# A change to a kernel

A Trainium2 kernel in raw Bass for eight cores. Each change is traced through the code before it is run; then its result is given, and at the end why.

## The inputs

From the reference program:

~~~python
D_MODEL = 2048
BATCH = 4
SEQ = 2048
DEPTH = 1
CHUNK = 64
N_PAST_CHUNKS = 8
BAND = (N_PAST_CHUNKS + 1) * CHUNK
ATTN_WIDTH = D_MODEL // 2
ATTN_HEAD_DIM = 64
ATTN_HEADS = ATTN_WIDTH // ATTN_HEAD_DIM
MAX_REL = 4 * CHUNK
REC_WIDTH = D_MODEL - ATTN_WIDTH
REC_HEAD_DIM = 128
REC_HEADS = REC_WIDTH // REC_HEAD_DIM
MIX_WIDTH = ATTN_WIDTH + REC_WIDTH
IN_PROJ_WIDTH = 3 * ATTN_WIDTH + 4 * REC_WIDTH
D_FF = ((8 * D_MODEL // 3 + 255) // 256) * 256
ALPHA = (2 * DEPTH) ** 0.25
BETA = (8 * DEPTH) ** -0.25
EPS = 1e-5
N_MOD = 6
def setup_inputs(seed: int = 0) -> dict:
    key = jax.random.key(seed)
    ks = jax.random.split(key, 20)
    f32 = jnp.float32
    nrm = lambda k, shape, s: jax.random.normal(k, shape, f32) * s
    return {
        "x": nrm(ks[0], (BATCH, SEQ, D_MODEL), 1.0),
        "c": nrm(ks[1], (BATCH, D_MODEL), 1.0),
        "w_ada": nrm(ks[2], (DEPTH, D_MODEL, N_MOD * D_MODEL), 0.5 * D_MODEL ** -0.5),
        "b_ada": nrm(ks[3], (DEPTH, N_MOD * D_MODEL), 0.01),
        "w_in": nrm(ks[4], (DEPTH, D_MODEL, IN_PROJ_WIDTH), D_MODEL ** -0.5),
        "rel_bias": nrm(ks[5], (DEPTH, ATTN_HEADS, 2 * MAX_REL + 1), 0.1),
        "attn_norm_g": 1.0 + nrm(ks[6], (DEPTH, ATTN_WIDTH), 0.02),
        "lb_logits": nrm(ks[7], (DEPTH + 1, REC_WIDTH), 0.1),
        "gnorm_g": 1.0 + nrm(ks[8], (DEPTH, REC_HEAD_DIM), 0.02),
        "w_o": nrm(ks[9], (DEPTH, MIX_WIDTH, D_MODEL), BETA * MIX_WIDTH ** -0.5),
        "ln1_g": 1.0 + nrm(ks[10], (DEPTH, D_MODEL), 0.02),
        "ln1_b": nrm(ks[11], (DEPTH, D_MODEL), 0.01),
        "w_ffn_in": nrm(ks[12], (DEPTH, D_MODEL, 2 * D_FF), D_MODEL ** -0.5),
        "w_ffn_out": nrm(ks[13], (DEPTH, D_FF, D_MODEL), BETA * D_FF ** -0.5),
        "ln2_g": 1.0 + nrm(ks[14], (DEPTH, D_MODEL), 0.02),
        "ln2_b": nrm(ks[15], (DEPTH, D_MODEL), 0.01),
    }
~~~

## The kernel

This version passes the check below. Parts that the changes do not touch are left out, as marked.

~~~python
import numpy as np
import concourse.bass as bass
import concourse.mybir as mybir
from concourse.bass_utils import run_bass_kernel_spmd
F32 = mybir.dt.float32
BF16 = mybir.dt.bfloat16
AF = mybir.ActivationFunctionType
ALU = mybir.AluOpType
AX = mybir.AxisListType
D = 2048
SEQ = 2048
NB = 4
# ... lines 13 to 18 left out
KB = 1024
class Sig:
# ... lines 21 to 25 left out
    def inc(self, ins, *event, by=1):
        ins.then_inc(self.h, by)
        self.n += by
        self.table[(self.name,) + event] = self.n
    def at(self, *event):
        if self.table["final"]:
            return self.table[(self.name,) + event]
        return 1
# ... lines 34 to 58 left out
    for ga in range(4):
# ... lines 60 to 67 left out
    bank, before, last, i = {}, {}, {}, 0
# ... lines 69 to 72 left out
        before[name] = last.get(b)
# ... lines 74 to 93 left out
def emit_program(table):
# ... lines 95 to 106 left out
    biasd = dt("biastab", [16, 128, 640], F32, kind="ExternalInput").ap()
# ... lines 108 to 119 left out
    RING, CONST, OT, HT, W = 0, 48 * KB, 67 * KB, 99 * KB, 163 * KB
    def sb(name, off, shape, dtype):
        return nc.alloc_sbuf_tensor_at("sb_" + name, shape, dtype, offset=BASE + off)
    con = [CONST]
    def const(name, shape, dtype):
        n = 2 if dtype == BF16 else 4
        for d_ in shape[1:]:
            n *= d_
        t = sb(name, con[0], shape, dtype)
        con[0] += (n + 31) // 32 * 32
        assert con[0] <= OT, con[0] - OT
        return t
    slot16 = [sb("slot%d" % i, RING + i * 16 * KB, [128, 16, 512], BF16) for i in range(3)]
    slot8 = [sb("half%d" % i, RING + i * 8 * KB, [128, 16, 256], BF16) for i in range(6)]
    ringE = [sb("ringE%d" % i, RING + i * 4 * KB, [128, 4, 512], BF16) for i in range(12)]
    ident_f = const("ident_f", [128, 128], F32)
    ident_b = const("ident_b", [128, 128], BF16)
    valid = const("valid", [128, NT], F32)
    modfm = const("modfm", [128, 96], F32)
    modT = const("modT", [128, 128], F32)
    epst = const("epst", [128, 1], F32)
    onec = const("onec", [128, 1], F32)
    lbt = const("lbt", [128, 8], F32)
    homl = const("homl", [128, 8], F32)
    lbh = const("lbh", [128, 8], F32)
    nq = const("nq", [128, 8], F32)
    c_f = const("c_f", [128, 16], F32)
    c_act = const("c_act", [128, 16], BF16)
    bada = const("bada", [128, 96], F32)
    lbl = const("lbl", [128, 16], F32)
    st6 = [const("st6_%d" % i, [128, 4, 6], F32) for i in range(8)]
    mvt = [const("mv_%d" % i, [128, 2], F32) for i in range(8)]
    sdt = [const("sd_%d" % i, [128, 1], F32) for i in range(8)]
    rst = [const("rs_%d" % i, [128, 1], F32) for i in range(8)]
    nmt = [const("nm_%d" % i, [128, 1], F32) for i in range(8)]
    smt = [const("smt_%d" % i, [128, 8], F32) for i in range(8)]
    nmx = const("nmx", [128, 2, 4], F32)
    ssum = const("ssum", [128, 2, 4], F32)
    oss = const("oss", [128, 4], F32)
    ott = const("ott", [128, 4], F32)
    oxx = const("oxx", [128, 4], F32)
    oln = const("oln", [128, 4], F32)
    ors = const("ors", [128, 4], F32)
    gex = const("gex", [128, 2], F32)
    dd = const("dd", [128, 2, 4], F32)
    G4 = [const("G4_%d" % i, [128, 2, 4], F32) for i in range(2)]
    e0 = [const("e0_%d" % i, [128, 2], F32) for i in range(2)]
    ssR = [const("ssR%d" % i, [128, 8], F32) for i in range(2)]
    lnR = const("lnR", [128, 8], F32)
    rsR = [const("rsR%d" % i, [128, 8], F32) for i in range(2)]
    junk = const("junk", [128, 2, 128], BF16)
    MIX = con[0]
    attn_t = const("attn_t", [128, 1024], F32)
    Sh = [const("Sh%d" % i, [128, 256], F32) for i in range(4)]
    V_ = sb("V_", MIX, [128, 256], F32)
    tmpS = sb("tmpS", MIX + KB, [128, 256], F32)
    Sbf = [sb("Sbf%d" % i, MIX + 2 * KB + i * 512, [128, 256], BF16) for i in range(2)]
    tok = [sb("tok%d" % i, MIX + 3 * KB + i * 512, [128, 256], BF16) for i in range(2)]
    cmask = const("cmask", [128, 128], F32)
    gng_t = const("gng_t", [128, 128], F32)
    atsb = [const("atsb%d" % i, [128, 256], BF16) for i in range(2)]
    onb2 = [const("onb2_%d" % i, [128, 256], BF16) for i in range(2)]
    mrow = const("mrow", [128, 512], BF16)
    big_r = const("big_r", [128, 128], F32)
    one_r = const("one_r", [128, 128], BF16)
    h2row = [sb("h2row%d" % i, MIX + i * 4 * KB, [128, 2048], BF16) for i in range(2)]
    jrow = sb("jrow", MIX + 8 * KB, [128, 2048], BF16)
    rb1 = sb("rb1", MIX, [128, 2048], F32)
    assert MIX + 12 * KB <= OT
    hT = [sb("hT%d" % i, HT + i * 16 * KB, [128, 16, 512], BF16) for i in range(4)]
    oT = sb("oT", OT, [128, 16, TOK], BF16)
    xb = [sb("xb%d" % i, OT + i * 8 * KB, [128, 2048], F32) for i in range(4)] + \
         [sb("xb%d" % (4 + i), HT + (32 + i * 8) * KB, [128, 2048], F32) for i in range(4)]
    xrow = {T: xb[T] for T in range(8)}
    xrow.update({8: xb[0], 9: xb[1], 10: xb[6], 11: xb[7], 12: xb[0], 13: xb[1], 14: xb[0], 15: xb[1]})
    S1bc = sb("S1bc", OT + 16 * KB, [128, 2048], F32)
    SH1bc = sb("SH1bc", OT + 24 * KB, [128, 2048], F32)
    hth = [sb("hth%d" % i, W + i * 4 * KB, [128, 2, 512], F32) for i in range(2)]
    hln = [sb("hln%d" % i, W + (8 + i * 4) * KB, [128, 2, 512], F32) for i in range(2)]
    hbb = [sb("hbb%d" % i, W + (16 + i * 4) * KB, [128, 2, 512], F32) for i in range(2)]
    hkh = [sb("hkh%d" % i, W + (24 + i * 2) * KB, [128, 2, 512], BF16) for i in range(2)]
    hkt = [sb("hkt%d" % i, W + (28 + i * 2) * KB, [128, 4, 256], BF16) for i in range(2)]
    hisb = [sb("hisb%d" % i, W + (32 + i * 4) * KB, [128, 8, 256], BF16) for i in range(2)]
    hrow = sb("hrow", W + 40 * KB, [128, 2048], BF16)
    ATT = [HT, W]
# ... lines 205 to 211 stand in the diff
    o_sb = sb("o_sb", W + 41 * KB, [128, 4, 64], F32)
    o_sq = sb("o_sq", W + 42 * KB, [128, 4, 64], F32)
    onb = [sb("onb%d" % i, W + 43 * KB + i * 512, [128, 256], BF16) for i in range(2)]
    isb = sb("isb", HT, [128, 8, 1024], BF16)
    th = sb("th", HT + 16 * KB, [128, 2, 512], F32)
    lnf = sb("lnf", HT + 20 * KB, [128, 2, 512], F32)
    bb = sb("bb", HT + 24 * KB, [128, 2, 512], F32)
    cc = sb("cc", HT + 28 * KB, [128, 2, 512], F32)
    gate = [sb("gate%d" % i, W + (8 + i * 4) * KB, [128, 4, 256], F32) for i in range(2)]
    sq = sb("sq", W + 16 * KB, [128, 2, 512], F32)
    ep = sb("ep", W + 20 * KB, [128, 2, 512], F32)
    nkT = [sb("nkT%d" % i, W + (24 + i * 2) * KB, [128, 2, 512], BF16) for i in range(2)]
    qtT = [sb("qtT%d" % i, W + (28 + i * 2) * KB, [128, 2, 512], BF16) for i in range(2)]
    t1 = [sb("t1_%d" % i, W + (32 + i * 4) * KB, [128, 4, 256], F32) for i in range(2)]
    x1all = sb("x1p", HT, [128, 8, 2048], F32)
    x1 = [x1all[:, (T + 4) % 8, :] for T in range(8)]
    g1bc = sb("g1bc", W, [128, 2048], F32)
    ln1g_t = sb("ln1g_t", W + 8 * KB, [128, 2048], F32)
    ln1b_t = sb("ln1b_t", W + 16 * KB, [128, 2048], F32)
    S2bc = sb("S2bc", W + 24 * KB, [128, 2048], F32)
    SH2bc = sb("SH2bc", W + 32 * KB, [128, 2048], F32)
    ztmp = [sb("ztmp%d" % i, W + 40 * KB + i * 2 * KB, [128, 512], F32) for i in range(2)]
    h2T = sb("h2T", OT, [128, 16, TOK], BF16)
    actall = sb("actT", HT, [128, 44, TOK], BF16)
    actT = [actall[:, (j + 16) % 44, :] for j in range(44)]
    sgb = [sb("sgb%d" % i, W + 40 * KB + i * 2 * KB, [128, 512], F32) for i in range(2)]
    adaX = sb("adaX", HT, [128, 16, 512], BF16)
    g2bc = sb("g2bc", W + 24 * KB, [128, 2048], F32)
    ln2g_t = sb("ln2g_t", OT, [128, 2048], F32)
    ln2b_t = sb("ln2b_t", OT + 8 * KB, [128, 2048], F32)
    zt = [sb("zt%d" % i, OT + 16 * KB + i * 2 * KB, [128, 512], F32) for i in range(8)]
    rb = [sb("rb0", W + 32 * KB, [128, 2048], F32), rb1]
    tmpy = sgb
    lowb = [nc.alloc_psum_tensor("pp_ps%d" % i, [128, 512], F32) for i in range(2)]
    S3 = nc.alloc_psum_tensor("pp_S", [128, 1536], F32)
    H3 = nc.alloc_psum_tensor("pp_H", [128, 1536], F32)
    ps = [lowb[0][:], lowb[1][:]] + [S3[:, i * 512:(i + 1) * 512] for i in range(3)] + [H3[:, i * 512:(i + 1) * 512] for i in range(3)]
    psb = [p.bitcast(BF16) for p in ps]
    psP = H3[:].bitcast(BF16)[:, 0:2048].rearrange("p (b c) -> p b c", b=2)[:, :, 0:640]
    def sig(name):
        return Sig(nc, name, table)
    consts = sig("consts")
    mconsts = sig("mconsts")
    w16_in = [sig("w16_in%d" % i) for i in range(3)]
    w8_in = [sig("w8_in%d" % i) for i in range(6)]
# ... lines 257 to 263 stand in the diff
    x1_in = [sig("x1_in%d" % i) for i in range(8)]
    ln1g_in = sig("ln1g_in")
    ln1b_in = sig("ln1b_in")
    ln2g_in = sig("ln2g_in")
    ln2b_in = sig("ln2b_in")
    g1_in = sig("g1_in")
    g2_in = sig("g2_in")
    S2_in = sig("S2_in")
    SH2_in = sig("SH2_in")
    x1_out = [sig("x1_out%d" % i) for i in range(8)]
    z_in = [sig("z_in%d" % i) for i in range(8)]
    z_out = [sig("z_out%d" % i) for i in range(8)]
    row_in = [sig("row_in%d" % i) for i in range(2)]
    o_out = [sig("o_out%d" % i) for i in range(2)]
    p_const = sig("p_const")
    pe_unit = sig("pe_unit")
    pe_tr = sig("pe_tr")
    pe_s = sig("pe_s")
    pe_pt = sig("pe_pt")
    pe_o = sig("pe_o")
    pe_at = sig("pe_at")
    pe_ds = sig("pe_ds")
    pe_w2 = sig("pe_w2")
    a_const = sig("a_const")
    a_ev = sig("a_ev")
    a_ln = sig("a_ln")
    a_rs = sig("a_rs")
    a_norm = sig("a_norm")
    a_h = sig("a_h")
    a_mod = sig("a_mod")
    a_exp = sig("a_exp")
    a_pt = sig("a_pt")
    a_oT = sig("a_oT")
    a_gate = sig("a_gate")
    a_sbf = sig("a_sbf")
    a_sq = sig("a_sq")
    a_ss = sig("a_ss")
    a_h2 = sig("a_h2")
    a_sg = sig("a_sg")
    v_const = sig("v_const")
    v_ev = sig("v_ev")
    v_mod = sig("v_mod")
    v_st = sig("v_st")
    v_mv = sig("v_mv")
    v_rs = sig("v_rs")
    v_h = sig("v_h")
    v_ln = sig("v_ln")
    v_add = sig("v_add")
    v_max = sig("v_max")
    v_on = sig("v_on")
    v_gate = sig("v_gate")
    v_nk = sig("v_nk")
    v_tok = sig("v_tok")
    v_state = sig("v_state")
    v_at = sig("v_at")
    v_o = sig("v_o")
    v_z1 = sig("v_z1")
    v_x1 = sig("v_x1")
    v_mu = sig("v_mu")
    v_h2 = sig("v_h2")
    v_act = sig("v_act")
    v_z = sig("v_z")
    v_out = sig("v_out")
    w_ada_v = w_ada.rearrange("(k p) n -> p k n", p=128)
    w_in_v = w_in.rearrange("(k p) n -> p k n", p=128)
    w_o_v = w_o.rearrange("(k p) n -> p k n", p=128)
    w_f1_v = w_f1.rearrange("(k p) n -> p k n", p=128)
    w_f2_v = w_f2.rearrange("(k p) n -> p k n", p=128)
    mflat = mscr.rearrange("a b -> (a b)")
    C_Q, C_K, C_V, C_QB, C_F, C_I, C_G = 0, 1024, 2048, 3072, 4096, 5120, 6144
    ADA_SLOT = {i: (i + 1) % 3 for i in range(8)}
    def ada_slot(nb):
        return ADA_SLOT[nb] if nb < 8 else (1 if nb == 19 else 2)
    def ada_place(nb):
        return (adaX, adaX_in) if nb >= 20 else (slot16[ada_slot(nb)], w16_in[ada_slot(nb)])
    def mod_row(which):
        return mflat[which * 2048:(which + 1) * 2048].unsqueeze(0).to_broadcast([128, 2048])
    def evac(name):
        s_ = v_ev if on_dve(name) else a_ev
        return s_, s_.at(*name)
    def pool_prog(g):
# ... lines 345 to 351 left out
        def load(sem, dst, d0, wd, src, s0, *event):
            for k0 in range(0, 16, 4):
                sem.inc(g.dma_start(out=dst[:, k0:k0 + 4, d0:d0 + wd], in_=src[:, k0:k0 + 4, s0:s0 + wd]), *event, by=16)
        def after(*unit):
            g.wait_ge(pe_unit.h, pe_unit.at(*unit))
        def load_ada(nb):
            if 3 <= nb < 8:
                after("A", nb - 3)
            elif nb == 19:
                after("V", 3, 15)
            elif nb == 20:
                g.wait_ge(v_h2.h, v_h2.at("d", 5))
            elif nb >= 8:
# ... lines 365 to 384 left out
        def load_fq(gr):
            if gr == 0:
                after("A", 19)
            elif gr == 1:
# ... lines 389 to 416 left out
        load_q(0)
        load_ada(10)
        load_v(0)
        load_ada(11)
        load_k(1)
        load_v(1)
        load_q(1)
        load_ada(12)
        load_ada(13)
        load_k(2)
        load_ada(14)
        load_q(2)
        load_ada(15)
        load_v(2)
        load_ada(16)
        load_k(3)
        load_q(3)
        load_ada(17)
        load_v(3)
        load_ada(18)
        after("A", 18)
        load(w16_in[2], slot16[2], 0, 512, w_in_v, C_I, "im", 0)
        after("Q", 3, 1, 1)
        after("K", 3, 3, 1)
        load(w16_in[0], slot16[0], 0, 512, w_in_v, C_I + 512, "im", 1)
        load_ada(19)
        load_fq(0)
        load_g(0)
        load_g(1)
        load_fq(1)
        load_fq(2)
        load_g(2)
        load_fq(3)
        load_g(3)
        after("QB", 2, 3, 1)
        load_wo(0, 1, "wo", 0)
        after("QB", 3, 3, 1)
        load_wo(1, 2, "wo", 1)
        after("G", 3, 15)
        load_wo(2, 0, "wo", 2)
        after("wo", 0, 3)
        load_wo(3, 1, "wo", 3)
        after("wo", 1, 7)
        load_wo(0, 2, "wo", 0, "again")
        for j2 in range(22):
            if j2 in (4, 6, 8, 10):
                load_ada(18 + j2 // 2)
            load_f1(j2)
        for n in range(44):
            nb, g4 = n // 11, n % 11
            if n < 12:
                after("f1", 39 + 2 * (n // 4), 1, "u")
            else:
                nbo, go = (n - 12) // 11, (n - 12) % 11
                if go < (10 if nbo == 2 else 9):
                    g.wait_ge(pe_w2.h, pe_w2.at(nbo, max(go, 1)))
                else:
                    after("f2", nbo, 7)
            i = (n + 4) % 12
            ringE_in[i].inc(g.dma_start(out=ringE[i][:], in_=w_f2_v[:, 4 * g4:4 * g4 + 4, nb * 512:(nb + 1) * 512]), n, by=16)
    def sp_prog(s):
        for d_, s_ in ((c_f, cfm), (lbl, lbfm), (ident_f, identd), (bada, badafm), (valid, validd)):
            consts.inc(s.dma_start(out=d_[:], in_=s_), "first", by=16)
        def x_load(T):
            x_in[T % 8].inc(s.dma_start(out=xrow[T][:], in_=xs[T * 128:(T + 1) * 128, :]), T, by=16)
        for T in range(8):
            x_load(T)
        for d_, s_ in ((cmask, cmaskd), (gng_t, gng), (attn_t, attng)):
            mconsts.inc(s.dma_start(out=d_[:], in_=s_), "all", by=16)
        s.wait_ge(a_mod.h, a_mod.at("T1"))
        mod_out[0].inc(s.dma_start(out=mscr[0:32, :], in_=modT[0:32, :]), "all", by=16)
        s.wait_ge(mod_out[0].h, mod_out[0].at("all"))
        s.wait_ge(pe_tr.h, pe_tr.at("x", 3, 3))
        S1_in.inc(s.dma_start(out=S1bc[:], in_=mod_row(1)), "row", by=16)
        SH1_in.inc(s.dma_start(out=SH1bc[:], in_=mod_row(0)), "row", by=16)
        x_load(8)
        x_load(9)
        s.wait_ge(pe_tr.h, pe_tr.at("x", 7, 3))
        x_load(10)
        x_load(11)
# ... lines 497 to 509 stand in the diff
        s.wait_ge(pe_o.h, pe_o.at("a", 3, 15, 1))
        g1_in.inc(s.dma_start(out=g1bc[:], in_=mod_row(2)), "row", by=16)
        def x1_load(T):
            x1_in[T].inc(s.dma_start(out=x1[T], in_=xs[1024 + T * 128:1024 + (T + 1) * 128, :]), "x", by=16)
        s.wait_ge(pe_unit.h, pe_unit.at("G", 3, 15))
        for T in range(4):
            x1_load(T)
        s.wait_ge(pe_o.h, pe_o.at("r", 7, 3))
        s.wait_ge(v_gate.h, v_gate.at("qt", 7, 1))
        for T in range(4, 8):
            x1_load(T)
        s.wait_ge(v_o.h, v_o.at("t1", 7, 3))
        ln1g_in.inc(s.dma_start(out=ln1g_t[:], in_=ln1g), "row", by=16)
        ln1b_in.inc(s.dma_start(out=ln1b_t[:], in_=ln1b), "row", by=16)
        S2_in.inc(s.dma_start(out=S2bc[:], in_=mod_row(4)), "row", by=16)
        s.wait_ge(v_o.h, v_o.at("fin", 7, 3))
        SH2_in.inc(s.dma_start(out=SH2bc[:], in_=mod_row(3)), "row", by=16)
        for T in range(8):
            s.wait_ge(v_x1.h, v_x1.at("b", T))
            x1_out[T].inc(s.dma_start(out=zscr[T * 128:(T + 1) * 128, :], in_=x1[T]), "x1", by=16)
        s.wait_ge(a_mod.h, a_mod.at("T3"))
        mod_out[2].inc(s.dma_start(out=mscr[80:96, :], in_=modT[0:16, :]), "all", by=16)
        s.wait_ge(mod_out[2].h, mod_out[2].at("all"))
        s.wait_ge(v_h2.h, v_h2.at("d", 7))
        g2_in.inc(s.dma_start(out=g2bc[:], in_=mod_row(5)), "row", by=16)
        s.wait_ge(pe_unit.h, pe_unit.at("f1", 43, 1, "u"))
        def z_load(nb, T):
            if nb > 0:
                s.wait_ge(z_out[T].h, z_out[T].at(nb - 1))
                s.wait_ge(v_st.h, v_st.at("out", nb - 1, T))
            else:
                s.wait_ge(x1_out[T].h, x1_out[T].at("x1"))
            z_in[T].inc(s.dma_start(out=zt[T][:], in_=zscr[T * 128:(T + 1) * 128, nb * 512:(nb + 1) * 512]), nb, by=16)
        def row_load(T):
            s.wait_ge(z_out[T].h, z_out[T].at(2))
            if T >= 2:
                s.wait_ge(o_out[T % 2].h, o_out[T % 2].at(T - 2))
            row_in[T % 2].inc(s.dma_start(out=rb[T % 2][:, 0:1536], in_=zscr[T * 128:(T + 1) * 128, 0:1536]), T, by=16)
        for T in range(8):
            z_load(0, T)
        ln2g_in.inc(s.dma_start(out=ln2g_t[:], in_=ln2g), "row", by=16)
        ln2b_in.inc(s.dma_start(out=ln2b_t[:], in_=ln2b), "row", by=16)
        for nb in range(3):
            for T in range(8):
                s.wait_ge(v_z.h, v_z.at("z", nb, T))
                z_out[T].inc(s.dma_start(out=zscr[T * 128:(T + 1) * 128, nb * 512:(nb + 1) * 512], in_=zt[T][:]), nb, by=16)
            for T in range(8):
                z_load(nb + 1, T)
        row_load(0)
        row_load(1)
        for T in range(8):
            for hf in range(2):
                s.wait_ge(v_out.h, v_out.at("b", T, hf))
                o_out[T % 2].inc(s.dma_start(out=outd[T * 128:(T + 1) * 128, hf * 1024:(hf + 1) * 1024], in_=rb[T % 2][:, hf * 1024:(hf + 1) * 1024]), T, by=16)
            if T < 6:
                row_load(T + 2)
        for i in range(2):
            s.wait_ge(o_out[i].h, o_out[i].at(6 + i))
    def pe_prog(pe):
        seen = set()
        def once(sem, *event):
            if (sem.name,) + event not in seen:
                seen.add((sem.name,) + event)
                pe.wait_ge(sem.h, sem.at(*event))
        def need_h(*tiles):
            for T in tiles:
                if T < 8:
                    once(a_h, "x", T, 2)
                    once(v_h, "x", T, 3)
                else:
                    once(a_h, "x", T, 1)
        def unit(kind, *arg, lo=0, hi=16):
            name = (kind,) + arg
            bank = ps[UNIT_BANK[name]]
            if lo == 0:
                if UNIT_BEFORE[name] is not None:
                    sem, count = evac(UNIT_BEFORE[name])
                    pe.wait_ge(sem.h, count)
            if kind == "A":
                nb, = arg
# ... lines 590 to 600 left out
            elif kind in ("F", "QB"):
# ... lines 602 to 604 left out
            elif kind in ("K", "Q"):
# ... lines 606 to 609 left out
            elif kind == "I":
                gr, T = arg
                w, c0, wd = slot16[gr % 2], 256, 256
            elif kind == "V":
# ... lines 614 to 616 left out
            elif kind == "J":
# ... lines 618 to 645 left out
        def x_tr(T):
            pe.wait_ge(a_norm.h, a_norm.at("x", T))
            for q in range(4):
                if T > 0 and q % 2 == 0:
                    pe.wait_ge(a_h.h, a_h.at("x", T - 1, q))
                elif T > 0:
# ... lines 652 to 656 left out
        def ln_tr(T):
            pe.wait_ge(v_ln.h, v_ln.at("b", T))
# ... lines 659 to 678 left out
        def k_ds(gr, tg):
# ... lines 680 to 689 left out
            pe_ds.inc(mm, "h", gr, tg)
# ... lines 691 to 753 left out
        def scores(ga, T, pair):
            par = ga % 2
            pr = pair
            if T == 8 and pair == 0:
# ... lines 758 to 760 left out
            was = (ga, T) if pair == 1 else before_a(ga, T)
            if was is not None:
                pe.wait_ge(v_add.h, v_add.at(*was, 1 - pair))
            elif ga == 0:
# ... lines 765 to 770 left out
            for hd in range(2):
                rows = slice(hd * 64, (hd + 1) * 64)
                q = qT[par][rows, pr, off:off + 128]
                for lo, hi in ((512, 640), (0, 512)) if hd == 0 else ((384, 640), (0, 384)):
                    if hd == 1 and lo == 0:
                        pe.wait_ge(pe_s.h, pe_s.at("shared", ga, T, pair))
                    o_ = S3[:, hd * 640 + lo:hd * 640 + hi]
# ... lines 778 to 781 left out
                    if lo == 512:
                        pe_s.inc(mm, "shared", ga, T, pair)
            pe_s.inc(mm, ga, T, pair)
        def p_tr(ga, T, pair):
            was = (ga, T) if pair == 1 else before_a(ga, T)
            if was is not None:
                pe.wait_ge(a_pt.h, a_pt.at(*was, 1 - pair))
            else:
                pe.wait_ge(a_h.h, a_h.at("x", 15, 1))
            for hd in range(2):
                pe.wait_ge(a_exp.h, a_exp.at(ga, T, 2 * pair + hd))
                for jb in range(5):
                    mm = pe.transpose(psP[:, hd, jb * 128:(jb + 1) * 128], Pb[pair][:, hd, jb * 128:(jb + 1) * 128], ident_b[:])
            pe_pt.inc(mm, ga, T, pair)
        def p_v(ga, T, pair):
            par = ga % 2
            if T == 8 and pair == 0:
# ... lines 799 to 801 left out
            if pair == 0:
# ... lines 803 to 807 left out
            elif before_a(ga, T) is not None:
                pe.wait_ge(a_oT.h, a_oT.at("a", *before_a(ga, T)))
            pe.wait_ge(a_pt.h, a_pt.at(ga, T, pair))
            for hd in range(2):
                h = 2 * pair + hd
                for jb in range(5):
                    mm = pe.matmul(ps[7][:, h * 64:(h + 1) * 64], PTb[pair][:, hd, jb * 128:(jb + 1) * 128], vt[par][:, T - 8 + jb, h * 64:(h + 1) * 64], start=jb == 0, stop=jb == 4)
            pe_o.inc(mm, "a", ga, T, pair)
# ... lines 816 to 822 left out
        for ga in range(4):
# ... lines 824 to 861 left out
        def ds_o(n, p):
# ... lines 863 to 869 left out
            if not last_of_group(n, p):
                if p > 0:
                    pe.wait_ge(v_state.h, v_state.at("tmp", n, p - 1))
                elif n % 2 == 1:
                    pe.wait_ge(v_state.h, v_state.at("tmp", n - 1, 3))
                elif n > 0:
# ... lines 876 to 878 left out
                pe_ds.inc(mm, "r", n, p)
# ... lines 880 to 896 left out
        for n in range(8):
            gr, tg = n // 2, 2 + n % 2
            if n == 0:
                pe.wait_ge(v_add.h, v_add.at(3, 15, 1))
# ... lines 901 to 939 left out
        def wo(nb, T, lo=0, hi=16):
# ... lines 941 to 945 left out
            elif nb == 0:
                once(w16_in[i], "wo", 0, "again")
            if lo == 0:
# ... lines 949 to 952 left out
                elif n < 16:
                    pe.wait_ge(v_z1.h, v_z1.at("m", *WO[n - 3]))
                elif n < 19:
                    pe.wait_ge(a_oT.h, a_oT.at("r", 7, 3))
                elif n < 22:
# ... lines 958 to 1022 left out
        after = {2: 4, 3: 5, 4: 6, 5: 7}
# ... lines 1024 to 1087 left out
    def act_prog(a):
# ... lines 1089 to 1136 left out
        def h_i(gr, T):
            bank = unit("I", gr, T)
            if gr >= 2:
                a.wait_ge(pe_ds.h, pe_ds.at("h", gr - 2, T // 4))
# ... lines 1141 to 1201 left out
        def proj(kind, ga, *arg):
# ... lines 1203 to 1207 left out
            elif kind == "Q":
                tq, pr = arg
                ins = act(qT[par][:, pr, tq * 512:(tq + 1) * 512], bank, AF.Copy, scale=-0.125)
            elif kind == "V":
# ... lines 1212 to 1233 left out
        def p_exp(ga, T, h):
# ... lines 1235 to 1238 left out
            a_exp.inc(act(Pb[h // 2][:, h % 2, :], sS[:, h % 2, :], AF.Exp, scale=-1.0, bias=nmx[:, T % 2, h:h + 1], accum_out=ssum[:, T % 2, h:h + 1]), ga, T, h)
        def p_out(ga, T, pair):
            a.wait_ge(pe_pt.h, pe_pt.at(ga, T, pair))
            was = before_a(ga, T)
            if was is not None:
                a.wait_ge(pe_o.h, pe_o.at("a", *was, pair))
            a_pt.inc(act(PTb[pair][:], psP, AF.Copy), ga, T, pair)
# ... lines 1246 to 1254 left out
        for ga in range(4):
# ... lines 1256 to 1321 left out
        def r_sbf(n, p):
            if p >= 2:
                a.wait_ge(pe_o.h, pe_o.at("r", n, p - 2))
            elif n > 0:
# ... lines 1326 to 1329 left out
            elif n % 2 == 0:
# ... lines 1331 to 1475 left out
    def dve_prog(v):
# ... lines 1477 to 1494 left out
        v_const.inc(v.tensor_copy(out=ident_b[:], in_=ident_f[:]), "ident_b")
        v_const.inc(v.tensor_tensor(out=lbl[:, 0:8], in0=lbl[:, 0:8], in1=lbl[:, 8:16], op=ALU.subtract), "lbl")
        v.wait_ge(a_const.h, a_const.at("lbt"))
        v_const.inc(v.tensor_scalar(out=homl[:], in0=lbt[:], scalar1=-0.25, scalar2=0.25, op0=ALU.mult, op1=ALU.add), "homl")
        v_const.inc(v.tensor_scalar(out=lbh[:], in0=lbt[:], scalar1=0.25, scalar2=0.75, op0=ALU.mult, op1=ALU.add), "lbh")
        v_const.inc(v.tensor_scalar(out=nq[:], in0=lbt[:], scalar1=0.25, scalar2=-0.25, op0=ALU.mult, op1=ALU.add), "nq")
# ... lines 1501 to 1510 left out
        v_mod.inc(v.tensor_tensor(out=modfm[:, 0:32], in0=ps[7][:, 0:32], in1=bada[:, 0:32], op=ALU.add), "m1")
        v.wait_ge(v_mod.h, v_mod.at("m1"))
        v_mod.inc(v.tensor_scalar(out=modfm[:, 16:32], in0=modfm[:, 16:32], scalar1=1.0, scalar2=None, op0=ALU.add), "sc1")
        v.wait_ge(v_mod.h, v_mod.at("sc1"))
        def ln_a(T):
            v.wait_ge(S1_in.h, S1_in.at("row"))
            v.wait_ge(v_mv.h, v_mv.at("x", T))
            v_ln.inc(v.scalar_tensor_tensor(out=xrow[T][:], in0=xrow[T][:], scalar=mvt[T % 8][:, 0:1], in1=S1bc[:], op0=ALU.subtract, op1=ALU.mult), "a", T)
        def ln_b(T):
            v.wait_ge(SH1_in.h, SH1_in.at("row"))
            v.wait_ge(a_rs.h, a_rs.at("x", T))
            v.wait_ge(v_ln.h, v_ln.at("a", T))
            if T > 8:
                v.wait_ge(pe_tr.h, pe_tr.at("hrow", T - 1, 1))
            v_ln.inc(v.scalar_tensor_tensor(out=hrow[:], in0=xrow[T][:], scalar=rst[T % 8][:, 0:1], in1=SH1bc[:], op0=ALU.mult, op1=ALU.add), "b", T)
# ... lines 1526 to 1537 left out
                v_nk.inc(v.scalar_tensor_tensor(out=hkh[tg][:], in0=hth[tg][:], scalar=1.0, in1=hln[tg][:], op0=ALU.subtract, op1=ALU.mult), "h", gr, tg)
        def h_tok(gr, tg):
            v.wait_ge(pe_tr.h, pe_tr.at("kh", gr, tg))
            if gr > 0:
                v.wait_ge(pe_ds.h, pe_ds.at("h", gr - 1, tg))
            v_tok.inc(v.tensor_copy(out=hkt[tg][:].rearrange("p t d -> p (t d)"), in_=psb[3]), "h", gr, tg)
        def h_state(gr, tg):
            v.wait_ge(pe_ds.h, pe_ds.at("h", gr, tg))
            if tg == 0:
                v.wait_ge(a_gate.h, a_gate.at("gex", gr))
                for hh in range(2):
                    hs = slice(hh * 128, (hh + 1) * 128)
                    ins = v.tensor_scalar(out=Sh[gr][:, hs], in0=ps[4][:, hs], scalar1=gex[:, hh:hh + 1], scalar2=None, op0=ALU.mult)
            else:
                v.wait_ge(v_state.h, v_state.at("h", gr, 0))
                ins = v.tensor_tensor(out=Sh[gr][:], in0=Sh[gr][:], in1=ps[4][:, 0:256], op=ALU.add)
            v_state.inc(ins, "h", gr, tg)
        def proj(kind, ga, *arg):
            name = (kind, ga) + arg
            par = ga % 2
            v.wait_ge(pe_unit.h, pe_unit.at(*name))
            bank = ps[UNIT_BANK[name]]
            if kind == "K":
                tg, pr = arg
                ins = v.tensor_copy(out=kT[par][:, pr, (tg - 1) * 512:tg * 512], in_=bank)
            elif kind == "Q":
                tq, pr = arg
                ins = v.tensor_scalar(out=qT[par][:, pr, tq * 512:(tq + 1) * 512], in0=bank, scalar1=-0.125, scalar2=None, op0=ALU.mult)
            elif kind == "V":
                ins = v.tensor_copy(out=vt[par][:, arg[0] - 4, :], in_=bank[:, 0:256])
            elif kind == "J":
                ins = v.tensor_copy(out=isb[:, ga - 8, 512:1024], in_=bank)
            else:
                ins = v.tensor_tensor(out=modfm[:, 4 * ga:4 * ga + 4], in0=bank[:, 0:4], in1=bada[:, 4 * ga:4 * ga + 4], op=ALU.add)
            v_ev.inc(ins, *name)
        for T in range(8):
            x_quarter(T, 1)
            x_quarter(T, 3)
        stats(8)
        stats(9)
        h_chain(0)
        for gr in range(1, 4):
            T = 6 + 2 * gr
            ln_a(T)
            ln_b(T)
            h_tok(gr - 1, 0)
            ln_a(T + 1)
            h_state(gr - 1, 0)
            h_tok(gr - 1, 1)
            if gr < 3:
                stats(T + 2)
            h_state(gr - 1, 1)
            if gr < 3:
                stats(T + 3)
            ln_b(T + 1)
            proj("A", 7 + gr)
            h_chain(gr)
        proj("K", 0, 1, 1)
        stats(14)
        stats(15)
        h_tok(3, 0)
        proj("K", 0, 2, 1)
        h_state(3, 0)
        h_tok(3, 1)
        proj("V", 0, 5)
        proj("V", 0, 7)
        h_state(3, 1)
        ln_a(14)
        proj("V", 0, 9)
        ln_b(14)
        proj("V", 0, 11)
        ln_a(15)
        ln_b(15)
        proj("Q", 0, 0, 1)
        proj("K", 0, 3, 1)
        proj("V", 0, 13)
        proj("V", 0, 15)
        proj("Q", 0, 1, 1)
        proj("A", 11)
        def before_a(ga, T):
# ... lines 1618 to 1630 stand in the diff
                h = 2 * pair + hd
                v_max.inc(v.tensor_reduce(out=nmx[:, T % 2, h:h + 1], in_=sS[:, hd, :], axis=AX.X, op=ALU.min), ga, T, h)
        def o_square(ga, T):
            v.wait_ge(pe_o.h, pe_o.at("a", ga, T, 1))
            v_on.inc(v.tensor_copy(out=o_sb[:].rearrange("p h d -> p (h d)"), in_=ps[7][:, 0:256]), "copy", ga, T)
            v.wait_ge(a_exp.h, a_exp.at(ga, T, 3))
            v_on.inc(v.scalar_tensor_tensor(out=ott[:], in0=ssum[:, T % 2, :], scalar=EPS, in1=ssum[:, T % 2, :], op0=ALU.mult, op1=ALU.mult), "t", ga, T)
            v.wait_ge(v_on.h, v_on.at("copy", ga, T))
            v_on.inc(v.tensor_tensor(out=o_sq[:], in0=o_sb[:], in1=o_sb[:], op=ALU.mult), "sq", ga, T)
            v.wait_ge(v_on.h, v_on.at("sq", ga, T))
            v_on.inc(v.tensor_reduce(out=oss[:], in_=o_sq[:], axis=AX.X, op=ALU.add), "ss", ga, T)
            v.wait_ge(v_on.h, v_on.at("ss", ga, T))
            v_on.inc(v.scalar_tensor_tensor(out=oxx[:], in0=oss[:], scalar=1.0 / 64, in1=ott[:], op0=ALU.mult, op1=ALU.add), "x", ga, T)
        def o_scale(ga, T):
            v.wait_ge(a_rs.h, a_rs.at("a", ga, T))
            v_on.inc(v.tensor_tensor(out=o_sb[:], in0=o_sb[:], in1=ors[:].unsqueeze(2).to_broadcast([128, 4, 64]), op=ALU.mult), "n", ga, T)
            v.wait_ge(v_on.h, v_on.at("n", ga, T))
            if ga == 0 and T == 8:
                v.wait_ge(mconsts.h, mconsts.at("all"))
            if ga > 0 or T >= 10:
                gp, Tp = (ga, T - 2) if T >= 10 else (ga - 1, T + 6)
                v.wait_ge(pe_tr.h, pe_tr.at("onb", gp, Tp))
            v_on.inc(v.tensor_tensor(out=onb[T % 2][:].rearrange("p (h d) -> p h d", h=4), in0=o_sb[:],
                                     in1=attn_t[:, ga * 256:(ga + 1) * 256].rearrange("p (h d) -> p h d", h=4), op=ALU.mult), "onb", ga, T)
        for ga in range(4):
            for s in range(8):
                T = 8 + s
                was = before_a(ga, T)
                ends = [u[:-2] for u in attn_units(ga, s) if u[-1] == 16 and on_dve(u[:-2])]
                add_max(ga, T, 0)
                if was is not None:
                    o_square(*was)
                if len(ends) == 2:
                    proj(*ends[0])
                add_max(ga, T, 1)
                if was is not None:
                    o_scale(*was)
                proj(*ends[-1])
                if (ga, s) in ADA_ATTN:
                    proj("A", ADA_ATTN[ga, s])
        v.wait_ge(v_ev.h, v_ev.at("A", 19))
        v_mod.inc(v.tensor_scalar(out=modfm[:, 64:80], in0=modfm[:, 64:80], scalar1=1.0, scalar2=None, op0=ALU.add), "sc2")
        v_state.inc(v.memset(ps[4][64:128, 0:256], 0.0), "at0")
        def r_scan(n):
            for hh in range(2):
                v.wait_ge(a_gate.h, a_gate.at("ln", n, hh))
                if n > 0:
                    v.wait_ge(a_gate.h, a_gate.at("e0", n - 1))
                v_gate.inc(v.tensor_tensor_scan(out=bb[:, hh, :], data0=onec[:].to_broadcast([128, 512]), data1=lnf[:, hh, :], initial=0.0,
                                                op0=ALU.mult, op1=ALU.add), "scan", n, hh)
                v.wait_ge(v_gate.h, v_gate.at("scan", n, hh))
                bv = bb[:, hh, :].rearrange("p (j t) -> p j t", t=128)
                v_gate.inc(v.tensor_tensor(out=cc[:, hh, :].rearrange("p (j t) -> p j t", t=128), in0=bv, in1=bv[:, :, 63:64].to_broadcast([128, 4, 128]),
                                           op=ALU.subtract), "c", n, hh)
            v.tensor_tensor(out=dd[:, :, 0:3], in0=bb[:, :, 191:512:128], in1=bb[:, :, 63:384:128], op=ALU.subtract)
            v_gate.inc(v.tensor_tensor(out=dd[:, :, 3:4], in0=bb[:, :, 511:512], in1=bb[:, :, 447:448], op=ALU.subtract), "dd", n)
        def r_nk(n):
            gr = n // 2
            for hh in range(2):
                v.wait_ge(a_gate.h, a_gate.at("en", n, hh))
                if n >= 2:
                    v.wait_ge(pe_at.h, pe_at.at(n - 2, 3))
                v_nk.inc(v.scalar_tensor_tensor(out=nkT[n % 2][:, hh, :], in0=th[:, hh, :], scalar=1.0, in1=lnf[:, hh, :], op0=ALU.subtract, op1=ALU.mult), "r", n, hh)
                v.wait_ge(a_gate.h, a_gate.at("ep", n, hh))
                v.wait_ge(a_ev.h, a_ev.at("QB", gr, 2 + n % 2, hh))
                if n >= 2:
                    v.wait_ge(pe_o.h, pe_o.at("r", n - 2, 3))
                hd = gr * 2 + hh
                v_gate.inc(v.scalar_tensor_tensor(out=qtT[n % 2][:, hh, :], in0=sq[:, hh, :], scalar=nq[:, hd:hd + 1], in1=ep[:, hh, :], op0=ALU.mult, op1=ALU.mult), "qt", n, hh)
        def r_init(n):
            v.wait_ge(a_sbf.h, a_sbf.at(n, 0))
            if n % 2 == 1:
                v.wait_ge(v_state.h, v_state.at("V", n - 1, 3))
            src = Sh[n // 2] if n % 2 == 0 else V_
            for hh in range(2):
                hs = slice(hh * 128, (hh + 1) * 128)
                ins = v.tensor_scalar(out=V_[:, hs], in0=src[:, hs], scalar1=e0[n % 2][:, hh:hh + 1], scalar2=None, op0=ALU.mult)
            v_state.inc(ins, "V0", n)
        def r_mask(n, p):
            v.wait_ge(pe_tr.h, pe_tr.at("nk", n, p))
            if p >= 2:
                v.wait_ge(pe_ds.h, pe_ds.at("r", n, p - 2))
            elif n > 0:
# ... lines 1714 to 1720 left out
        def r_post(n, p):
            gr, tg = n // 2, 2 + n % 2
            if not (n % 2 == 1 and p == 3):
                v.wait_ge(pe_ds.h, pe_ds.at("r", n, p))
# ... lines 1725 to 1736 left out
        def r_fin(n, p):
# ... lines 1738 to 1741 left out
            elif n > 0:
# ... lines 1743 to 2033 left out
~~~

## The check

Each version is built for the chip and then run in the instruction-level simulator with its race detector on. The run must end, and the outputs must be finite and agree with the reference within bounds. A version can fail by a data race, a semaphore race, a deadlock, NaN or inf, wrong values, a read of memory that it has not written, or a refusal by the build. The simulator fills memory that was never written with NaN and refuses most reads of bytes that still belong to an earlier tile.

## Change 1, to the kernel above

~~~diff
--- before.py
+++ after.py
@@ -205,7 +205,7 @@
     kT = [sb("kT%d" % i, ATT[i], [128, 2, 1536], BF16) for i in range(2)]
     vt = [sb("vt%d" % i, ATT[i] + 6 * KB, [128, 12, 256], BF16) for i in range(2)]
     qT = [sb("qT%d" % i, ATT[i] + 12 * KB, [128, 2, 1024], BF16) for i in range(2)]
-    btab = sb("btab", W + 16 * KB, [128, 4, 640], F32)
+    btab = [sb("btab0", W + 16 * KB, [128, 4, 640], F32), sb("btab1", OT + 16 * KB, [128, 4, 640], F32)]
     sS = sb("sS", W + 26 * KB, [128, 2, 640], F32)
     Pb = [sb("P%d" % i, W + 31 * KB + i * 2560, [128, 2, 640], BF16) for i in range(2)]
     PTb = [sb("PT%d" % i, W + 36 * KB + i * 2560, [128, 2, 640], BF16) for i in range(2)]
@@ -257,7 +257,7 @@
     ringE_in = [sig("ringE_in%d" % i) for i in range(12)]
     x_in = [sig("x_in%d" % i) for i in range(8)]
     adaX_in = sig("adaX_in")
-    btab_in = [sig("btab_in%d" % i) for i in range(4)]
+    btab_in = [[sig("btab%d_in%d" % (j, i)) for i in range(4)] for j in range(2)]
     mod_out = [sig("mod_out%d" % i) for i in range(3)]
     S1_in = sig("S1_in")
     SH1_in = sig("SH1_in")
@@ -497,13 +497,15 @@
         for T in range(12, 16):
             s.wait_ge(v_ln.h, v_ln.at("b", T - 4 if T < 14 else T - 2))
             x_load(T)
-        s.wait_ge(pe_ds.h, pe_ds.at("h", 3, 1))
-        for h in range(4):
-            btab_in[h].inc(s.dma_start(out=btab[:, h, :], in_=biasd[h]), 0, by=16)
-        for ga in range(1, 4):
+        for ga in range(4):
+            if ga == 0:
+                s.wait_ge(pe_ds.h, pe_ds.at("h", 3, 1))
+            elif ga == 1:
+                s.wait_ge(v_ln.h, v_ln.at("b", 15))
+            else:
+                s.wait_ge(v_add.h, v_add.at(ga - 2, 15, 1))
             for h in range(4):
-                s.wait_ge(v_add.h, v_add.at(ga - 1, 15, h // 2))
-                btab_in[h].inc(s.dma_start(out=btab[:, h, :], in_=biasd[ga * 4 + h]), ga, by=16)
+                btab_in[ga % 2][h].inc(s.dma_start(out=btab[ga % 2][:, h, :], in_=biasd[ga * 4 + h]), ga, by=16)
         s.wait_ge(a_mod.h, a_mod.at("T2"))
         mod_out[1].inc(s.dma_start(out=mscr[32:80, :], in_=modT[32:80, :]), "all", by=16)
         s.wait_ge(mod_out[1].h, mod_out[1].at("all"))
@@ -1618,13 +1620,13 @@
             return (ga, T - 1) if T > 8 else ((ga - 1, 15) if ga > 0 else None)
         def add_max(ga, T, pair):
             v.wait_ge(pe_s.h, pe_s.at(ga, T, pair))
-            v.wait_ge(btab_in[2 * pair].h, btab_in[2 * pair].at(ga))
-            v.wait_ge(btab_in[2 * pair + 1].h, btab_in[2 * pair + 1].at(ga))
+            for h in (2 * pair, 2 * pair + 1):
+                v.wait_ge(btab_in[ga % 2][h].h, btab_in[ga % 2][h].at(ga))
             if pair == 1:
                 v.wait_ge(a_exp.h, a_exp.at(ga, T, 1))
             elif before_a(ga, T) is not None:
                 v.wait_ge(a_exp.h, a_exp.at(*before_a(ga, T), 3))
-            v_add.inc(v.tensor_tensor(out=sS[:].rearrange("p h u -> p (h u)"), in0=S3[:, 0:1280], in1=btab[:, 2 * pair:2 * pair + 2, :].rearrange("p h u -> p (h u)"),
+            v_add.inc(v.tensor_tensor(out=sS[:].rearrange("p h u -> p (h u)"), in0=S3[:, 0:1280], in1=btab[ga % 2][:, 2 * pair:2 * pair + 2, :].rearrange("p h u -> p (h u)"),
                                       op=ALU.subtract), ga, T, pair)
             v.wait_ge(v_add.h, v_add.at(ga, T, pair))
             for hd in range(2):
~~~

### Trace

1. The hunks in order:
   - Hunk 1: `btab` becomes a list. `btab0` stays at W+16 KB and `btab1` is new at OT+16 KB; each is [128, 4, 640] F32.
   - Hunk 2: `btab_in` goes from 4 semaphores to 2×4, named `btab0_in0`..`btab1_in3`.
   - Hunk 3: the sync queue's bias loads become one loop over `ga`, with gates `pe_ds ("h",3,1)`, `v_ln ("b",15)`, `v_add (0,15,1)` and `v_add (1,15,1)`. The per-pair waits on `v_add (ga-1,15,h//2)` go.
   - Hunk 4: `add_max` waits on and reads set `ga % 2`.

2. Extent of the new buffer. One partition holds 4·640·4 = 10240 B, so `btab1` covers OT+16 KB to OT+26 KB. The named tensors there are:
   - `xb[2]` (OT+16..24) and `xb[3]` (OT+24..32);
   - `S1bc` (OT+16..24) and `SH1bc` (OT+24..32);
   - `oT` (OT..OT+32), and later `h2T` and `zt`.

   `ln2g_t` and `ln2b_t` end at OT+16 KB. The constants and MIX views end at or below OT by their asserts. HT begins at OT+32 KB, so nothing runs into `hT`. The buffer reuses space inside an existing region.

3. Do `S1bc` and `SH1bc` still have readers when the `ga == 1` load lands? The printed readers are `ln_a` (`in1=S1bc[:]`) and `ln_b` (`in1=SH1bc[:]`). The DVE order ends with `ln_a(14)`, `ln_b(14)`, `ln_a(15)`, `ln_b(15)`. `ln_b(15)` waits for `v_ln.at("a", T)` and then increments ("b",15), the last `v_ln` event in the printed sequence. The increment rides on the instruction itself, so it means completion. The load waits for `v_ln.at("b", 15)`, after the last reader of both rows. The earlier DMA writes into these rows were waited on through `S1_in` and `SH1_in` by the same readers, so write after write is ordered as well.

4. What of `xb[2]` and `xb[3]`? `xrow` maps tiles 2 and 3 there. Tiles 8 to 15 use only `xb[0]`, `xb[1]`, `xb[6]` and `xb[7]`. The late loads of tiles 12 to 15 go to `xb[0]` and `xb[1]`, at OT..OT+16 KB, below `btab1`. The sync queue itself waited for `pe_tr ("x",3,3)` before putting `S1bc` over `xb[2]` and `SH1bc` over `xb[3]`. No access there is left open.

5. Does `oT` get written under `btab1` during attention? With `TOK` columns in 2 bytes over 16 chunks in 32 KB, a chunk is 2 KB, so `btab1` lies on chunks 8 to 12. `ATTN_WIDTH` = 1024 gives 8 attention chunks and `REC_WIDTH` = 1024 gives 8 recurrent ones. In the natural order, attention takes chunks 0..7 (OT..OT+16 KB) and recurrence 8..15. The lines writing `oT` are left out, so that order is not shown.

6. When can a recurrent write reach chunks 8..12? The last read of `btab1` is `add_max(3, 15, 1)`, which increments `v_add (3,15,1)`. The PE recurrence starts with `if n == 0: pe.wait_ge(v_add.h, v_add.at(3, 15, 1))`. Recurrent outputs depend on PE products from that loop, so their evacuation into `oT` follows the last bias read. Later `h2T` and `zt` come after that.

7. Buffer 0 at W+16..26 KB. The first load keeps the gate `pe_ds ("h",3,1)` which protected `hbb` and `hkh` before. The `ga == 2` load waits for `v_add (0,15,1)`. That increment follows every `ga = 0` add on DVE, pair 0 included, because pair 1 of tile 15 is the last add of the group. The final reader is now `ga = 2`, earlier than before, so `sq` and `ep`, which take these bytes in the recurrence, stay behind the step 6 wait.

8. Buffer 1 reused at `ga = 3`: the load waits for `v_add (1,15,1)`, after the last `ga = 1` read.

9. Semaphore values. `btab0_in*` goes 16 at `ga` 0 and 32 at `ga` 2; `btab1_in*` goes 16 at `ga` 1 and 32 at `ga` 3. Could a wait for 16 be filled by the second transfer? The Trainium skill's DMA page warns that two in-flight DMAs sharing a semaphore can do this. Here the second DMA on each semaphore is issued only after a `v_add` whose instruction stands behind waits on all four of the set's semaphores at 16: tile 15 pair 0 for h = 0, 1 and pair 1 for h = 2, 3. Each therefore has a single transfer in flight. The table key uses the distinct name plus `ga`, so no entries collide.

10. Is there a semaphore limit? The printed `sig` list gives 134 before and 138 after, against 256 in hardware.

11. Deadlock. The sync queue now blocks on `v_ln ("b",15)` between the first and second loads. On DVE, `h_state(3,1)`, which itself needs `pe_ds ("h",3,1)`, precedes `ln_a(14)`, and `ln_b(15)` comes before any `add_max`. The loads of `x` tiles 14 and 15 were issued earlier in the sync queue, so `ln_b(15)` waits on nothing behind the block. The `ga = 2` load needs attention groups 0 only, whose biases are issued by then; `ga = 3` needs group 1, likewise loaded. No cycle appears.

12. Removed waits. `v_add (2,15,·)` no longer precedes `a_mod ("T2")` on the sync queue. What follows has its own gates: the `mscr` store waits for `a_mod ("T2")`, and `g1bc` at W waits for `pe_o ("a",3,15,1)`, which lies beyond all of group 3's scores and therefore beyond group 2's adds. `x1_load`, after it, sits behind that wait and `pe_unit ("G",3,15)`. The removal uncovers nothing printed.

13. Operands. `add_max` keeps one PSUM input (`S3`) and one SBUF input. `btab[ga % 2][:, 2 * pair:2 * pair + 2, :]` is 2·640 = 1280 columns, matching `S3[:, 0:1280]`. The DMA destination `[:, h, :]` is [128, 640], matching `biasd[...]`. First reads of `btab1` come at `ga = 1` behind all four waits, so no unwritten bytes are read.

14. Weighing. No printed fault was found. The riskiest access is the `ga = 1` bias load over `S1bc` and `SH1bc`; `s.wait_ge(v_ln.h, v_ln.at("b", 15))` closes it at the start and the PE's `v_add (3,15,1)` wait at the end. The remaining doubt is the unseen `oT` chunk order. The forecast is that the version will pass.

Verdict before the run: it passes the check (chance of passing: 92 in 100).

### Result

The version passed the check. It also gave the right result on a Trainium2 chip.

## Why change 1 passed

A near version failed with a semaphore race:

~~~text
SemaphoreRace: DVE (I-16976) waits for semaphore $132 btab_in0 >= 16, which can be met by SP (I-20512) (incremented it to 16) and also by SP (I-20517) (incremented it to 32): on hardware the wait may pass after either.
~~~

From that version to this one:

~~~diff
--- before.py
+++ after.py
@@ -258,5 +258,5 @@
     x_in = [sig("x_in%d" % i) for i in range(8)]
     adaX_in = sig("adaX_in")
-    btab_in = [sig("btab_in%d" % i) for i in range(4)]
+    btab_in = [[sig("btab%d_in%d" % (j, i)) for i in range(4)] for j in range(2)]
     mod_out = [sig("mod_out%d" % i) for i in range(3)]
     S1_in = sig("S1_in")
@@ -506,5 +506,5 @@
                 s.wait_ge(v_add.h, v_add.at(ga - 2, 15, 1))
             for h in range(4):
-                btab_in[h].inc(s.dma_start(out=btab[ga % 2][:, h, :], in_=biasd[ga * 4 + h]), ga, by=16)
+                btab_in[ga % 2][h].inc(s.dma_start(out=btab[ga % 2][:, h, :], in_=biasd[ga * 4 + h]), ga, by=16)
         s.wait_ge(a_mod.h, a_mod.at("T2"))
         mod_out[1].inc(s.dma_start(out=mscr[32:80, :], in_=modT[32:80, :]), "all", by=16)
@@ -1621,6 +1621,6 @@
         def add_max(ga, T, pair):
             v.wait_ge(pe_s.h, pe_s.at(ga, T, pair))
-            v.wait_ge(btab_in[2 * pair].h, btab_in[2 * pair].at(ga))
-            v.wait_ge(btab_in[2 * pair + 1].h, btab_in[2 * pair + 1].at(ga))
+            for h in (2 * pair, 2 * pair + 1):
+                v.wait_ge(btab_in[ga % 2][h].h, btab_in[ga % 2][h].at(ga))
             if pair == 1:
                 v.wait_ge(a_exp.h, a_exp.at(ga, T, 1))
~~~

The easiest place to break is the prefetch. The loads for `ga` 0 and 1 can now both be issued before any bias is read: the `ga == 1` gate is only `v_ln.at("b", 15)`, and DVE reaches `ln_b(15)` before the first `add_max`. Nothing makes the first four transfers land before the next four start.

The near version let both sets raise one `btab_in[h]`. Its message names `btab_in0 >= 16`, met by an SP increment to 16 and by another to 32, which are the `ga` 0 and `ga` 1 loads of h = 0, since only the h = 0 loads raise that semaphore, by 16 each in the order of `ga`. The rule comes from the message and from the Trainium skill's DMA page: a count that either of two DMAs in flight can fill does not prove that the first has landed.

`btab_in[ga % 2][h].inc(...)` with the matching wait in `add_max` closes it. Each semaphore then serves `ga` and `ga + 2`, and the later load waits for `v_add.at(ga - 2, 15, 1)`, which follows DVE waits on all four of that set's semaphores. The old kernel got the same order from `v_add.at(ga - 1, 15, h // 2)`.

The bytes of `btab1` are freed by the `("b", 15)` wait, since `ln_b(15)` is the last printed reader of `SH1bc` and itself waits for `ln_a(15)`, the last printed reader of `S1bc`.

The trace in hindsight. The forecast was right. Step 9 decided it: it asked whether the second transfer could fill a wait for 16, and closed it with the `v_add` gate, the risk the near version met. Step 3 closed the start of the memory side, for `S1bc` and `SH1bc`. Step 10's 134 and 138 recount correctly.

Step 13 is false in "behind all four waits": `add_max` for pair 0 waits on two semaphores, h = 0 and 1, whose slices alone it reads; pair 1 waits on the other two.

Steps 5 and 6 rested on the left-out `oT` writers and chunk order, and step 11 partly on left-out PE and ACT lines. The pass settles both doubts for the simulator; the chip run gave the right result.

To carry over. To carry over, when a load is moved ahead so that two DMAs for one wait chain can be in flight together, check that each in-flight buffer has its own semaphore if its load is waited for by itself and not by the total of both, and that its next load is issued only behind an instruction that already waited for the earlier count.
